# A change to a kernel

A Trainium2 kernel in Tile for eight cores. Each change is traced through the code before it is run; then its result is given, and at the end why.

## The inputs

From the reference program:

~~~python
D_MODEL = 1024
BATCH = 1
SEQ = 256
DEPTH = 1
DEC_BATCH = 1
DEC_SEQ = 512
PAST_LEN = 128
HEAD_DIM = 64
A_GROUPS = 4
A_WIDTH = A_GROUPS * HEAD_DIM
CHUNK = 128
B_HEADS = 4
B_WIDTH = B_HEADS * 2 * HEAD_DIM
C_HEADS = 4
C_WIDTH = C_HEADS * HEAD_DIM
MIX_WIDTH = A_WIDTH + B_WIDTH + C_WIDTH
IN_WIDTH = 2 * A_WIDTH + 3 * B_WIDTH + 3 * C_WIDTH
GRID_W = 64
NA_ROWS_MAX = 8
NA_COLS = 16
RPB_ROWS = 2 * NA_ROWS_MAX - 1
RPB_COLS = 2 * NA_COLS - 1
D_FF = ((8 * D_MODEL // 3 + 255) // 256) * 256
DEEPNORM_ALPHA = (2 * DEPTH) ** 0.25
DEEPNORM_BETA = (8 * DEPTH) ** -0.25
LN_EPS = 1e-5
Q_BLOCK = 128
kernel_name = 'hybrid_gmlp_diffattn_natten_encoder'
_first_inputs = setup_float32
_narrow_inputs = setup_float32
~~~

The reference program's inputs, by name, type and shape, before any split over the cores:

~~~text
x_prompt: bfloat16 [1, 256, 1024]
x_sample: bfloat16 [1, 512, 1024]
w_in: bfloat16 [1, 1024, 2816]
w_out: bfloat16 [1, 1024, 1024]
a_ln_g: bfloat16 [1, 256]
a_ln_b: bfloat16 [1, 256]
a_w_s: bfloat16 [1, 4, 128, 128]
a_b_s: bfloat16 [1, 4, 128]
b_lambda_q1: bfloat16 [1, 64]
b_lambda_k1: bfloat16 [1, 64]
b_lambda_q2: bfloat16 [1, 64]
b_lambda_k2: bfloat16 [1, 64]
b_subln_g: bfloat16 [1, 128]
c_rpb: bfloat16 [1, 4, 15, 31]
w_gate: bfloat16 [1, 1024, 2816]
w_up: bfloat16 [1, 1024, 2816]
w_down: bfloat16 [1, 2816, 1024]
ln_g: bfloat16 [1, 2, 1024]
ln_b: bfloat16 [1, 2, 1024]
~~~

## The kernel

This version passes the check below. Lines that stand in the diff are not repeated here, as marked.

~~~python
import numpy as np
from concourse import mybir
# ... lines 3 to 11 stand in the diff
ALPHA = 2.0 ** 0.25
EPS = 1e-5
def input_shard_spec():
    return {
        "x_prompt": (None, "core_a", None),
        "x_sample": (None, "core_a", None),
        "w_gate": (None, None, HG),
        "w_up": (None, None, HG),
        "a_ln_g": (None, HG),
        "a_ln_b": (None, HG),
        "a_w_s": (None, HG, None, None),
# ... lines 23 to 46 stand in the diff
    res = {}
    masks = [get_dma_mask_from_physical(src, d) for d in dsts]
    for i in sorted(range(len(dsts)), key=lambda i: bin(masks[i]).count("1")):
        mine = [e for e in range(16) if (masks[i] & free) >> e & 1][:per]
        m = sum(1 << e for e in mine)
# ... lines 52 to 138 stand in the diff
        dve.memset(ones1[:], 1.0 / 128)
        onesf = T([64, 128], F32, "onesf")
# ... lines 141 to 148 stand in the diff
        stR = T([128, 4, 6], F32, "stR")
        mR = T([128, 2, 4, 96], BF, "mR")
        x1R = T([128, 4, 8, 96], BF, "x1R")
        hR = [T([128, 4, 2, 96], BF, f"hR{i}") for i in range(2)]
# ... lines 153 to 160 stand in the diff
                    base = arm.logical - me
                    yield me, [logical_to_physical_core_id(base + r, arm.node_id_4, trn_type="TRN2") for r in range(8)]
            def send(me, ph, lst, sem, masks=None):
                ms = masks or split_mask(ph[me], [ph[r] for r, _, _ in lst])
                tr = []
                for (r, dst, src), m in zip(lst, ms):
                    pa = PhysicalAddress.from_phys(ph[r])
                    tr.append(bass.RemoteDMATransfer(dma_engine_mask=m, srcs=[src], dsts=[bass.Dst(dst, rid=pa.rid, pnc=pa.pnc, write_sem=sem.sem)]))
                cc.remote_dma_fused(tr)
            xT = T([128, 8, 384], BF, "xT")
            for t in range(3):
                ps = PS(BF)
                for k in range(8):
                    pe.transpose(ps[:, k * 128:k * 128 + 128], x[:, t, k * 128:k * 128 + 128], ident[:])
                v = ps[:].rearrange("p (k n) -> p k n", k=8)
                dve.tensor_copy(out=xT[:, 0:4, t * 128:t * 128 + 128], in_=v[:, 0:4, :])
                act.copy(out=xT[:, 4:8, t * 128:t * 128 + 128], in_=v[:, 4:8, :])
            xres = T([128, 8, 96], BF, "xres")
            pool_e.tensor_copy(out=xres[:], in_=xT[:, :, bass.ds(hg * 96, 96)])
            def proj(col, n=128):
                ps = PS()
                for k in range(8):
                    pe.matmul(ps[:n, 0:384], lhsT=wi[:, k, col:col + n], rhs=xT[:, k, :], start=k == 0, stop=k == 7)
                return ps
            kB = T([128, 384], BF, "kB")
            ps = proj(0)
            dve.tensor_copy(out=kB[:], in_=ps[:, 0:384])
            qC = T([64, 384], BF, "qC")
            kC = T([64, 384], BF, "kC")
            ps = proj(128)
            act.copy(out=kC[:], in_=ps[64:128, 0:384])
            dve.tensor_copy(out=qC[:], in_=ps[0:64, 0:384])
            for me, ph in arms():
                m = get_dma_mask_from_physical(ph[me], ph[me ^ 4])
                es = [e for e in range(16) if m >> e & 1]
                a, b = sum(1 << e for e in es[0::2]), sum(1 << e for e in es[1::2])
                send(me, ph, [(me ^ 4, kvp[:], kB[:]), (me ^ 4, kcp[:], kC[:])], sk, [a, b])
            cc.wait_inc(sk, 8, acquire=[kvp[:], kcp[:]])
            vO = T([128, 3, 192], BF, "vO")
            u = T([128, 3, 64], F32, "u")
            vg = T([128, 3, 64], F32, "vg")
            st = T([128, 6], F32, "st")
            junk = T([128, 64], F32, "junk")
            for t in range(3):
                ps = PS()
                for k in range(8):
# ... lines 207 to 224 stand in the diff
            cols = T([128, 38], F32, "cols")
            dve.tensor_copy(out=cols[:], in_=ps[:, 0:38])
            wsT = T([128, 128], BF, "wsT")
            dve.tensor_copy(out=wsT[:], in_=ps[:, 128:256])
            g08 = T([128, 1], F32, "g08")
            dve.tensor_scalar(out=g08[:], in0=cols[:, 32:33], scalar1=0.8, scalar2=None, op0=ALU.mult)
            lp = T([64, 2], F32, "lp")
            dve.tensor_tensor(out=lp[:, 0:1], in0=cols[0:64, 34:35], in1=cols[0:64, 35:36], op=ALU.mult)
            dve.tensor_tensor(out=lp[:, 1:2], in0=cols[0:64, 36:37], in1=cols[0:64, 37:38], op=ALU.mult)
            ps = PS()
            pe.matmul(ps[:, 0:2], lhsT=onesf[:], rhs=lp[:], start=True, stop=True)
            el = T([128, 2], F32, "el")
            act.activation(out=el[:], in_=ps[:, 0:2], func=ACT.Exp)
# ... lines 238 to 264 stand in the diff
            dve.tensor_tensor(out=vg[:], in0=vg[:], in1=gab[:, 0:1, :].to_broadcast([128, 3, 64]), op=ALU.mult)
            dve.tensor_tensor(out=vln[:], in0=vg[:], in1=gab[:, 1:2, :].to_broadcast([128, 3, 64]), op=ALU.add)
            ps = PS()
            pe.matmul(ps[:, 0:192], lhsT=wsT[:], rhs=vln[:].rearrange("p t c -> p (t c)"), start=True, stop=True)
            aO = T([128, 3, 64], BF, "aO")
            dve.scalar_tensor_tensor(out=aO[:].rearrange("p t c -> p (t c)"), in0=ps[:, 0:192], scalar=cols[:, 33:34], in1=u[:].rearrange("p t c -> p (t c)"), op0=ALU.add, op1=ALU.mult)
            mixB = T([128, 384], BF, "mixB")
            mixCA = T([128, 384], BF, "mixCA")
            ps = PS(BF)
# ... lines 274 to 318 stand in the diff
                    pe.matmul(psT[:, kc], lhsT=pr[b][:, kc], rhs=dg[b][:], start=True, stop=False)
                    pe.matmul(psT[:, kc], lhsT=pr[b + 1][:, kc], rhs=dg[b + 1][:], start=False, stop=True)
                tB = aT[(a & 1) * 2]
                dve.tensor_copy(out=tB[:, 0:2 * n], in_=psT[:, 0:2 * n])
                psT = PS()
                for kb in range(nb):
                    kc = slice(kb * 128, kb * 128 + 128)
# ... lines 326 to 391 stand in the diff
            sg = [T([128, 384], BF, f"sg{i}") for i in range(2)]
            def up(col):
                ps = PS()
                for k in range(8):
                    pe.matmul(ps[:, 0:384].rearrange("p (s n) -> p s n", s=4), lhsT=wgu[:, k, col:col + 128], rhs=x1R[:, :, k, :], start=k == 0, stop=k == 7)
                return ps
            for m in range(6):
                s_ = sg[m % 2]
                if m < 5:
# ... lines 401 to 411 stand in the diff
                        g = me & 4
                        send(me, ph, [(g + r, hR[b][:, me & 3], hB[b][:, r]) for r in range(4)], (sh0, sh1)[b])
                    cc.wait_inc((sh0, sh1)[b], 16, acquire=[hR[b][:]])
            for me, ph in arms():
                g = me & 4
                q = me & 3
                ms = split_mask(ph[me], [ph[g + r] for r in range(4)])
# ... lines 419 to 448 stand in the diff
~~~

## The check

Each version is built for the chip and then run in the instruction-level simulator with its race detector on. The run must end, and the outputs must be finite and agree with the reference within bounds. A version can fail by a data race, a semaphore race, a deadlock, NaN or inf, wrong values, a read of memory that it has not written, or a refusal by the build. The simulator fills memory that was never written with NaN and refuses most reads of bytes that still belong to an earlier tile. Tile gives a tile its slot at its first write; tiles of one tag take their slots in the order in which the code first writes them, while other ready work may be reordered; a deadlock over slots is found when the kernel is built. The race detector takes semaphore waits and drains, with what follows from them, as order. Queue order serves between TensorE's matmuls and transposes, except in the row-tile case below; on another engine it does not order a compute instruction's write after an earlier compute instruction's read, whatever the distance. It also counts as data races, when nothing orders them, two engines on one PSUM bank and 32-partition quadrant, reads included; two matmuls from different row tiles of one tiling mode into one bank and quadrant; and two Pool instructions in which different Q7 cores both read or both write the same 16 partitions, the cores being counted from each operand's start partition. A wait on an engine's compute instruction covers its earlier compute instructions. Most reads of SBUF or PSUM bytes last written under another tensor's name are refused, padding included.

## Change 1, to the kernel above

~~~diff
--- before.py
+++ after.py
@@ -3,9 +3,12 @@
 import concourse.bass as bass
 from concourse.libnrt import PhysicalAddress, get_dma_mask_from_physical, logical_to_physical_core_id
 NARMS = 128
+NCONST = 200
 BF = mybir.dt.bfloat16
 F32 = mybir.dt.float32
 U32 = mybir.dt.uint32
+I32 = mybir.dt.int32
+NWARM = 9
 ACT = mybir.ActivationFunctionType
 ALU = mybir.AluOpType
 HG = ("core_b", "hbm")
@@ -23,24 +26,19 @@
         "a_b_s": (None, HG, None),
         "c_rpb": (None, HG, None, None),
     }
-def alibi_table():
-    p = np.arange(128)[:, None]
-    tab = np.zeros((8, 128, 1024), np.float32)
+def const_table():
+    p = np.arange(128)
+    q = p % 64
+    st = np.clip(q - 8, 0, 48)[:, None]
+    k = np.arange(64)[None, :]
+    tab = np.zeros((8, 128, NCONST), np.float32)
+    tab[:, :, 0:64] = np.where((k >= st) & (k < st + 16), 0.0, -1e30)
+    tab[:, :, 64:192] = 8.0 * np.eye(128)[::-1]
     for r in range(8):
         s, h = r // 4, r % 4
         f = -8.0 * 2.0 ** (-2.0 * (h + 1))
-        c = np.arange(384)[None, :]
-        tab[r, :, 0:384] = f * np.abs(128 + p - c)
-        tab[r, :, 384:768] = f * np.abs(256 * (2 * s - 1) + 128 + p - c)
-        c = np.arange(128)[None, :]
-        tab[r, :, 768:896] = f * np.abs(p - c)
-        tab[r, :, 896:1024] = f * np.abs(128 * (2 * s - 1) + p - c)
+        tab[r, :, 192:197] = [-f, f, f * (2 * s - 1), 256 * f, 128 * f]
     return tab
-def window_mask():
-    q = np.arange(128) % 64
-    st = np.clip(q - 8, 0, 48)[:, None]
-    k = np.arange(64)[None, :]
-    return np.where((k >= st) & (k < st + 16), 0.0, -1e30).astype(np.float32)
 def split_mask(src, dsts):
     free = 0xFFFF
     per = 16 // len(dsts)
@@ -52,87 +50,111 @@
         free &= ~m
         res[i] = m
     return [res[i] for i in range(len(dsts))]
+def gather_masks(src, dst, n):
+    m = get_dma_mask_from_physical(src, dst)
+    es = [e for e in range(16) if m >> e & 1]
+    return [sum(1 << e for e in es[i::n]) for i in range(n)]
 def kernel(tc, ins, outs):
     nc = tc.nc
     sp, act, dve, pe, pool_e = nc.sync, nc.scalar, nc.vector, nc.tensor, nc.gpsimd
-    pid = sp.partition_id()
-    hh = pid % 4
-    ss = pid // 4
-    pidg = pool_e.partition_id()
-    hg = pidg % 4
-    ident_d = nc.inline_tensor(np.eye(128, dtype=np.float32))
-    flip_d = nc.inline_tensor((8.0 * np.eye(128)[::-1]).astype(np.float32))
-    mask_d = nc.inline_tensor(window_mask())
-    alibi_d = nc.inline_tensor(alibi_table())
+    const_d = nc.inline_tensor(const_table())
     scr = nc.dram_tensor("rpb_scr", [3, 384], BF)
+    SYNC = mybir.DependencyInfo(mybir.DependencyClass.Sync, mybir.DependencyReason.DATA)
+    def gate(dma, ev):
+        tc.add_manual_dep(dma.ins, ev.ins.name, SYNC)
     with tc.sbuf_pool(name="sb", bufs=1) as pool, tc.psum_pool(name="pp", bufs=8) as pp:
         def T(shape, dt, name):
             return pool.tile(shape, dt, name=name, tag=name)
         def PS(dt=F32):
             return pp.tile([128, 512 if dt == F32 else 1024], dt, name="ps", tag="ps")
-        identf = T([128, 128], F32, "identf")
-        sp.dma_start(out=identf[:], in_=ident_d[:])
         x = T([128, 3, 1024], BF, "x")
         sp.dma_start(out=x[:, 0, :], in_=ins["x_prompt"][0])
-        sp.dma_start(out=x[:, 1:3, :], in_=ins["x_sample"][0].rearrange("(a p) f -> p a f", p=128))
+        act.dma_start(out=x[:, 1:3, :], in_=ins["x_sample"][0].rearrange("(a p) f -> p a f", p=128))
+        pid = sp.partition_id()
+        hh = pid % 4
+        ss = pid // 4
+        warm = T([128, 512], BF, "warm")
+        dve.memset(warm[:].bitcast(U32), 0)
+        rrow = T([1, 3, 384], BF, "rrow")
+        dve.memset(rrow[:].bitcast(U32), 0)
+        i0 = T([128, 384], F32, "i0")
+        pool_e.iota(i0[:], pattern=[[-1, 384]], base=128, channel_multiplier=1, allow_small_or_imprecise_dtypes=True)
+        ident = T([128, 128], BF, "ident")
+        dve.tensor_scalar(out=ident[:], in0=i0[:, 128:256], scalar1=0.0, scalar2=None, op0=ALU.is_equal)
+        pswarm = PS()
+        for i in range(NWARM):
+            pe.matmul(pswarm[:], lhsT=warm[:, 0:128], rhs=warm[:], start=True, stop=True)
         win = ins["w_in"][0].rearrange("(k p) f -> p k f", p=128)
         wi = T([128, 8, 704], BF, "wi")
-        o = 0
-        for off, n in [(1024, 128), (2048, 64), (2304, 64), (1536, 128), (2560, 64), (0, 64), (256, 64), (512, 128)]:
-            sp.dma_start(out=wi[:, :, o:o + n], in_=win[:, :, bass.ds(hh * n + off, n)])
-            o += n
-        flipf = T([128, 128], F32, "flipf")
-        act.dma_start(out=flipf[:], in_=flip_d[:])
-        maskc = T([128, 64], F32, "maskc")
-        act.dma_start(out=maskc[:], in_=mask_d[:])
-        ws = T([128, 128], BF, "ws")
-        act.dma_start(out=ws[:], in_=ins["a_w_s"][0, 0])
-        rows = T([38, 128], BF, "rows")
-        dve.memset(rows[:], 0.0)
-        act.dma_start(out=rows[0:16, :], in_=ins["ln_g"][0].rearrange("n (k p) -> (n k) p", p=128))
-        act.dma_start(out=rows[16:32, :], in_=ins["ln_b"][0].rearrange("n (k p) -> (n k) p", p=128))
-        act.dma_start(out=rows[32:33, :], in_=ins["b_subln_g"][:])
-        act.dma_start(out=rows[33:34, :], in_=ins["a_b_s"][0])
-        for i, nm in enumerate(["b_lambda_q1", "b_lambda_k1", "b_lambda_q2", "b_lambda_k2"]):
-            act.dma_start(out=rows[34 + i:35 + i, 0:64], in_=ins[nm][:])
-        gab = T([128, 2, 64], BF, "gab")
-        for i, nm in enumerate(["a_ln_g", "a_ln_b"]):
-            act.dma_start(out=gab[:, i, :], in_=ins[nm][:].partition_broadcast(128) if False else
-                          bass.AP(ins[nm][:].tensor, offset=ins[nm][:].offset, ap=[[0, 128], [1, 64]]))
-        rrow = T([1, 3, 384], BF, "rrow")
-        dve.memset(rrow[:], 0.0)
+        win4 = ins["w_in"][0]
+        def wload(o, off, n, cnt=1, stride=0):
+            for c in range(cnt):
+                sp.dma_start(out=wi[:, :, o + c * n:o + c * n + n], in_=win[:, :, bass.ds(hh * n + off + c * stride, n)])
+        wload(0, 1024, 128)
+        wload(128, 2048, 64, 2, 256)
+        cst = T([128, NCONST], F32, "cst")
+        sp.dma_start(out=cst[:], in_=const_d[bass.ds(pid, 1)].rearrange("a p f -> (a p) f"))
         rp = ins["c_rpb"][0]
         sp.dma_start(out=rrow[:, 0, 64:64 + 217], in_=rp[0:1, 4:11, :].rearrange("a d c -> a (d c)"))
         sp.dma_start(out=rrow[:, 1, 64:64 + 217].rearrange("a (d c) -> a d c", d=7), in_=rp[0:1, bass.ds((1 - ss) * 8, 7), :])
         sp.dma_start(out=rrow[:, 2, 64:64 + 93].rearrange("a (d c) -> a d c", d=3), in_=rp[0:1, bass.ds((2 - ss) * 4, 3), :])
+        wload(256, 1536, 128)
+        wload(384, 2560, 64)
+        wload(448, 0, 64, 2, 256)
+        wload(576, 512, 128)
         sp.dma_start(out=scr[:].rearrange("w f -> (w f)").rearrange("(a f) -> a f", a=1), in_=rrow[:].rearrange("a w f -> a (w f)"))
+        ws = T([128, 128], BF, "ws")
+        sp.dma_start(out=ws[:], in_=ins["a_w_s"][0, 0])
+        gab = T([128, 2, 64], BF, "gab")
+        for i, nm in enumerate(["a_ln_g", "a_ln_b"]):
+            sp.dma_start(out=gab[:, i, :], in_=bass.AP(ins[nm][:].tensor, offset=ins[nm][:].offset, ap=[[0, 128], [1, 64]]))
+        rows = T([38, 128], BF, "rows")
+        dve.memset(rows[:], 0.0)
+        for i, nm in enumerate(["b_lambda_q1", "b_lambda_k1", "b_lambda_q2", "b_lambda_k2"]):
+            sp.dma_start(out=rows[34 + i:35 + i, 0:64], in_=ins[nm][:])
+        sp.dma_start(out=rows[33:34, :], in_=ins["a_b_s"][0])
+        sp.dma_start(out=rows[32:33, :], in_=ins["b_subln_g"][:])
         trev = T([128, 3, 6, 64], BF, "trev")
         for qb in range(2):
             for w in range(3):
                 sp.dma_start(out=trev[64 * qb:64 * qb + 64, w], in_=bass.AP(scr[:].tensor, offset=w * 384 + 16 + 31 * qb, ap=[[1, 64], [31, 6], [1, 64]]))
-        ali = T([128, 1024], F32, "ali")
-        sp.dma_start(out=ali[:], in_=alibi_d[bass.ds(pid, 1)].rearrange("a p f -> (a p) f"))
+        sp.dma_start(out=rows[0:16, :], in_=ins["ln_g"][0].rearrange("n (k p) -> (n k) p", p=128))
+        sp.dma_start(out=rows[16:32, :], in_=ins["ln_b"][0].rearrange("n (k p) -> (n k) p", p=128))
         wo = T([128, 2, 4, 1024], BF, "wo")
         wo_d = ins["w_out"][0]
-        sp.dma_start(out=wo[0:64, 1], in_=wo_d[768:1024].rearrange("(r p) f -> p r f", p=64))
-        sp.dma_start(out=wo[64:128, 1], in_=wo_d[0:256].rearrange("(r p) f -> p r f", p=64))
-        sp.dma_start(out=wo[:, 0], in_=wo_d[256:768].rearrange("(r p) f -> p r f", p=128))
         wgu = T([128, 8, 1408], BF, "wgu")
         wg_d = ins["w_gate"][0].rearrange("(k p) f -> p k f", p=128)
         wu_d = ins["w_up"][0].rearrange("(k p) f -> p k f", p=128)
-        sp.dma_start(out=wgu[:, :, 0:704], in_=wg_d)
-        sp.dma_start(out=wgu[:, :, 768:1408], in_=wu_d[:, :, 0:640])
-        sp.dma_start(out=wgu[:, :, 704:768], in_=wu_d[:, :, 640:704])
         wd = T([128, 22, 1024], BF, "wd")
         wd_d = ins["w_down"][0].rearrange("(r f) d -> r f d", r=4)
+        bulk = [
+            (wo[0:64, 1], wo_d[768:1024].rearrange("(r p) f -> p r f", p=64)),
+            (wo[64:128, 1], wo_d[0:256].rearrange("(r p) f -> p r f", p=64)),
+            (wo[:, 0], wo_d[256:768].rearrange("(r p) f -> p r f", p=128)),
+            (wgu[:, 0:4, 0:704], wg_d[:, 0:4]),
+            (wgu[:, 4:8, 0:704], wg_d[:, 4:8]),
+            (wgu[:, :, 704:768], wu_d[:, :, 640:704]),
+            (wgu[:, 0:4, 768:1408], wu_d[:, 0:4, 0:640]),
+            (wgu[:, 4:8, 768:1408], wu_d[:, 4:8, 0:640]),
+        ]
         for m in range(5):
-            sp.dma_start(out=wd[:, 4 * m:4 * m + 4, :], in_=wd_d[:, 128 * m:128 * m + 128, :].rearrange("r p d -> p r d"))
+            for r in range(0, 4, 2):
+                bulk.append((wd[:, 4 * m + r:4 * m + r + 2, :], wd_d[r:r + 2, 128 * m:128 * m + 128, :].rearrange("r p d -> p r d")))
         for r in range(4):
-            sp.dma_start(out=wd[64 * (r & 1):64 * (r & 1) + 64, 20 + r // 2, :], in_=wd_d[r, 640:704, :])
-        ident = T([128, 128], BF, "ident")
-        dve.tensor_copy(out=ident[:], in_=identf[:])
+            bulk.append((wd[64 * (r & 1):64 * (r & 1) + 64, 20 + r // 2, :], wd_d[r, 640:704, :]))
+        def load_bulk(n, ev):
+            for _ in range(n):
+                o_, i_ = bulk.pop(0)
+                d = sp.dma_start(out=o_, in_=i_)
+                gate(d, ev)
         flip = T([128, 128], BF, "flip")
-        dve.tensor_copy(out=flip[:], in_=flipf[:])
+        dve.tensor_copy(out=flip[:], in_=cst[:, 64:192])
+        maskc = cst[:, 0:64]
+        ali = T([128, 1408], F32, "ali")
+        dve.tensor_scalar(out=ali[:, 0:384], in0=i0[:], scalar1=cst[:, 192:193], scalar2=None, op0=ALU.mult)
+        dve.scalar_tensor_tensor(out=ali[:, 0:384], in0=i0[:], scalar=cst[:, 193:194], in1=ali[:, 0:384], op0=ALU.mult, op1=ALU.min)
+        dve.tensor_scalar(out=ali[:, 384:768], in0=i0[:], scalar1=cst[:, 194:195], scalar2=cst[:, 195:196], op0=ALU.mult, op1=ALU.add)
+        dve.tensor_scalar(out=ali[:, 768:896], in0=i0[:, 128:256], scalar1=cst[:, 194:195], scalar2=cst[:, 196:197], op0=ALU.mult, op1=ALU.add)
         onesk = T([128, 128], BF, "onesk")
         dve.memset(onesk[:], 1.0 / 1024)
         ones1 = T([128, 128], BF, "ones1")
@@ -141,8 +163,10 @@
         dve.memset(onesf[:], 1.0)
         eps = T([128, 1], F32, "eps")
         dve.memset(eps[:], EPS)
-        fin = T([96, 8, 1024], BF, "fin")
+        fin = T([128, 6, 1024], BF, "fin")
         pool_e.memset(fin[:].bitcast(U32), 0)
+        pidg = pool_e.partition_id()
+        hg = pidg % 4
         kvp = T([128, 384], BF, "kBp")
         kcp = T([64, 384], BF, "kCp")
         vp = T([128, 3, 192], BF, "vp")
@@ -153,8 +177,8 @@
         hR4 = T([128, 4, 96], BF, "hR4")
         hR5 = T([128, 2, 96], BF, "hR5")
         shared = [kvp[:], kcp[:], vp[:], stR[:], mR[:], x1R[:], hR[0][:], hR[1][:], hR4[:], hR5[:], fin[:]]
-        with tc.collective(replica_groups=[list(range(8))], shared_outs=shared, sems=10) as cc:
-            sk, sv, sst, smc, smb, sx1, sh0, sh1, sh2, sf = cc.sems
+        with tc.collective(replica_groups=[list(range(8))], shared_outs=shared, sems=11) as cc:
+            sk, sv, sst, smc, smb, sx1, sh0, sh1, sh2, sf0, sf1 = cc.sems
             def arms():
                 for arm in tc.SwitchCoreId([mybir.EngineType.Pool], n=NARMS):
                     me = arm.logical % 8
@@ -207,18 +231,18 @@
                     pe.matmul(ps[:, 0:320], lhsT=xT[:, k, t * 128:t * 128 + 128], rhs=wi[:, k, 256:576], start=k == 0, stop=k == 7)
                 act.activation(out=vg[:, t, :], in_=ps[:, 256:320], func=ACT.Gelu_apprx_tanh, accum_out=st[:, t:t + 1])
                 act.activation(out=u[:, t, :], in_=ps[:, 192:256], func=ACT.Gelu_apprx_tanh)
-                dve.tensor_copy(out=vO[:, t, :], in_=ps[:, 0:192])
+                vev = dve.tensor_copy(out=vO[:, t, :], in_=ps[:, 0:192])
                 dve.tensor_tensor_reduce(out=junk[:], in0=vg[:, t, :], in1=vg[:, t, :], scale=1.0, scalar=0.0, op0=ALU.mult, op1=ALU.add, accum_out=st[:, 3 + t:4 + t])
             for me, ph in arms():
+                g = me & 4
                 send(me, ph, [(me ^ 4, vp[:], vO[:])], sv)
+                send(me, ph, [(g + r, stR[:, me & 3, :], st[:]) for r in range(4)], sst)
             cc.wait_inc(sv, 8, acquire=[vp[:]])
-            for me, ph in arms():
-                g = me & 4
-                send(me, ph, [(g + r, stR[:, me & 3, :], st[:]) for r in range(4)], sst)
             cc.wait_inc(sst, 16, acquire=[stR[:]])
             qB = T([128, 384], BF, "qB")
             ps = proj(576)
             act.copy(out=qB[:], in_=ps[:, 0:384])
+            load_bulk(5, vev)
             ps = PS(BF)
             pe.transpose(ps[:, 0:38], rows[:], ident[0:38, 0:38])
             pe.transpose(ps[:, 128:256], ws[:], ident[:])
@@ -238,27 +262,26 @@
             nlam = T([128, 1], F32, "nlam")
             dve.tensor_tensor(out=nlam[:], in0=el[:, 1:2], in1=el[:, 0:1], op=ALU.subtract)
             dve.tensor_scalar(out=nlam[:], in0=nlam[:], scalar1=-0.2, scalar2=None, op0=ALU.add)
-            tb = T([128, 2, 384], F32, "tb")
-            tbp = T([128, 2, 128], F32, "tbp")
+            tb = T([128, 1408], F32, "tb")
             for w in range(3):
                 ps = PS()
-                pe.matmul(ps[:, 0:384], lhsT=flip[:], rhs=trev[:, w].rearrange("p e c -> p (e c)"), start=True, stop=True)
-                v = ps[:, 0:384].rearrange("p (e c) -> p e c", c=64)
-                if w < 2:
-                    dve.tensor_tensor(out=tb[:, w].rearrange("p (e c) -> p e c", c=64), in0=v, in1=maskc[:].unsqueeze(1).to_broadcast([128, 6, 64]), op=ALU.add)
-                if w == 0:
-                    dve.tensor_copy(out=tbp[:, 0], in_=tb[:, 0, 128:256])
-                if w == 2:
-                    dve.tensor_tensor(out=tbp[:, 1].rearrange("p (e c) -> p e c", c=64), in0=v[:, 0:2], in1=maskc[:].unsqueeze(1).to_broadcast([128, 2, 64]), op=ALU.add)
+                ne = 6 if w < 2 else 2
+                pe.matmul(ps[:, 0:64 * ne], lhsT=flip[:], rhs=trev[:, w, 0:ne].rearrange("p e c -> p (e c)"), start=True, stop=True)
+                dve.tensor_tensor(out=tb[:, w * 384:w * 384 + 64 * ne].rearrange("p (e c) -> p e c", c=64), in0=ps[:, 0:64 * ne].rearrange("p (e c) -> p e c", c=64), in1=maskc.unsqueeze(1).to_broadcast([128, ne, 64]), op=ALU.add)
             tot = T([128, 6], F32, "tot")
             dve.tensor_reduce(out=tot[:], in_=stR[:].rearrange("p r c -> p c r"), axis=mybir.AxisListType.X, op=ALU.add)
             dve.tensor_scalar(out=tot[:], in0=tot[:], scalar1=1.0 / 256, scalar2=None, op0=ALU.mult)
             msq = T([128, 3], F32, "msq")
             dve.tensor_tensor(out=msq[:], in0=tot[:, 0:3], in1=tot[:, 0:3], op=ALU.mult)
             dve.tensor_tensor(out=msq[:], in0=tot[:, 3:6], in1=msq[:], op=ALU.subtract)
+            dve.tensor_scalar(out=msq[:], in0=msq[:], scalar1=EPS, scalar2=None, op0=ALU.add)
             rsA = T([128, 3], F32, "rsA")
-            act.activation(out=rsA[:], in_=msq[:], func=ACT.Ln, bias=eps[:])
-            act.activation(out=rsA[:], in_=rsA[:], func=ACT.Exp, scale=-0.5)
+            tA = T([128, 3], F32, "tA")
+            dve.tensor_scalar(out=rsA[:].bitcast(I32), in0=msq[:].bitcast(I32), scalar1=-0.5, scalar2=1597463007.0, op0=ALU.mult, op1=ALU.add)
+            for it in range(3):
+                dve.tensor_tensor(out=tA[:], in0=rsA[:], in1=rsA[:], op=ALU.mult)
+                dve.scalar_tensor_tensor(out=tA[:], in0=tA[:], scalar=-0.5, in1=msq[:], op0=ALU.mult, op1=ALU.mult)
+                dve.scalar_tensor_tensor(out=rsA[:], in0=tA[:], scalar=1.5, in1=rsA[:], op0=ALU.add, op1=ALU.mult)
             for t in range(3):
                 dve.tensor_scalar(out=vg[:, t, :], in0=vg[:, t, :], scalar1=tot[:, t:t + 1], scalar2=rsA[:, t:t + 1], op0=ALU.subtract, op1=ALU.mult)
             vln = T([128, 3, 64], BF, "vln")
@@ -274,45 +297,55 @@
             for t in range(3):
                 pe.transpose(ps[0:64, t * 128:t * 128 + 128], aO[:, t, :], ident[:])
             dve.tensor_copy(out=mixCA[64:128, :], in_=ps[0:64, 0:384])
-            psOB = PS()
-            psOC = PS()
+            psO = {}
             sb = [T([128, 512], F32, f"sb{i}") for i in range(6)]
             pr = [T([128, 512], BF, f"pr{i}") for i in range(6)]
             aT = [T([128, 512], BF, f"aT{i}") for i in range(4)]
             dg = [T([128, 128], BF, f"dg{i}") for i in range(6)]
-            mx = T([128, 9], F32, "mx")
             nm = T([128, 9], F32, "nm")
             rs = T([128, 9], F32, "rs")
             rc = T([128, 9], F32, "rc")
-            alt = ali[:, 0:768].rearrange("p (w c) -> p w c", w=2)
-            alp = ali[:, 768:1024].rearrange("p (w c) -> p w c", w=2)
-            for a in (1, 2, 0):
+            sq = T([128, 384], BF, "sq")
+            def bias(t, a, n, off):
+                if a == 0:
+                    return t[:, 128:1408].rearrange("p (w c) -> p w c", c=640)[:, :, 0:128]
+                return t[:, 0:768].rearrange("p (w c) -> p w c", w=2)[:, :, off:off + 256]
+            def scores(a):
                 n = 128 if a == 0 else 256
                 qs = slice(a * 128, a * 128 + 128)
                 ks = slice(0, 128) if a == 0 else slice(128, 384)
+                out = []
                 for j in range(3):
-                    i = a * 3 + j
-                    jj = (a & 1) * 3 + j
                     ps = PS()
                     if j == 2:
                         lhs, own, peer = qC[:, qs], kC[:, ks], kcp[:, ks]
-                        bias = tbp[:] if a == 0 else tb[:, :, (4 - 2 * a) * 64:(4 - 2 * a) * 64 + 256]
                     else:
                         c = slice(64 * j, 64 * j + 64)
                         lhs, own, peer = qB[c, qs], kB[c, ks], kvp[c, ks]
-                        bias = alp if a == 0 else alt[:, :, (2 - a) * 128:(2 - a) * 128 + 256]
                     pe.matmul(ps[:, 0:n], lhsT=lhs, rhs=own, start=True, stop=True)
                     pe.matmul(ps[:, n:2 * n], lhsT=lhs, rhs=peer, start=True, stop=True)
-                    dve.tensor_tensor_reduce(out=sb[jj][:, 0:2 * n].rearrange("p (w c) -> p w c", w=2), in0=ps[:, 0:2 * n].rearrange("p (w c) -> p w c", w=2), in1=bias, scale=1.0, scalar=-3e38, op0=ALU.add, op1=ALU.max, accum_out=mx[:, i:i + 1])
-                    dve.tensor_scalar(out=nm[:, i:i + 1], in0=mx[:, i:i + 1], scalar1=-0.125, scalar2=None, op0=ALU.mult)
-                    act.activation(out=pr[jj][:, 0:2 * n], in_=sb[jj][:, 0:2 * n], func=ACT.Exp, bias=nm[:, i:i + 1], scale=0.125, accum_out=rs[:, i:i + 1])
+                    out.append(ps)
+                return out
+            def soft(a, pss):
+                n = 128 if a == 0 else 256
+                b = (a & 1) * 3
+                for j in range(3):
+                    i = a * 3 + j
+                    bi = bias(tb, a, n, (4 - 2 * a) * 64) if j == 2 else bias(ali, a, n, (2 - a) * 128)
+                    dve.tensor_tensor_reduce(out=sb[b + j][:, 0:2 * n].rearrange("p (w c) -> p w c", w=2), in0=pss[j][:, 0:2 * n].rearrange("p (w c) -> p w c", w=2), in1=bi, scale=-0.125, scalar=3e38, op0=ALU.add, op1=ALU.min, accum_out=nm[:, i:i + 1])
+                    act.activation(out=pr[b + j][:, 0:2 * n], in_=sb[b + j][:, 0:2 * n], func=ACT.Exp, bias=nm[:, i:i + 1], scale=-1.0, accum_out=rs[:, i:i + 1])
+                for j in range(3):
+                    i = a * 3 + j
                     dve.reciprocal(out=rc[:, i:i + 1], in_=rs[:, i:i + 1])
                     if j == 1:
-                        dve.tensor_scalar(out=dg[jj][:], in0=ident[:], scalar1=rc[:, i:i + 1], scalar2=nlam[:], op0=ALU.mult, op1=ALU.mult)
+                        pool_e.tensor_scalar(out=dg[b + j][:], in0=ident[:], scalar1=rc[:, i:i + 1], scalar2=nlam[:], op0=ALU.mult, op1=ALU.mult)
                     else:
-                        dve.tensor_scalar(out=dg[jj][:], in0=ident[:], scalar1=rc[:, i:i + 1], scalar2=None, op0=ALU.mult)
+                        pool_e.tensor_scalar(out=dg[b + j][:], in0=ident[:], scalar1=rc[:, i:i + 1], scalar2=None, op0=ALU.mult)
+            def mixv(a):
+                n = 128 if a == 0 else 256
                 b = (a & 1) * 3
                 nb = n // 64
+                qs = slice(a * 128, a * 128 + 128)
                 psT = PS()
                 for kb in range(nb):
                     kc = slice(kb * 128, kb * 128 + 128)
@@ -326,66 +359,89 @@
                     pe.matmul(psT[:, kc], lhsT=pr[b + 2][:, kc], rhs=dg[b + 2][:], start=True, stop=True)
                 tC = aT[(a & 1) * 2 + 1]
                 act.copy(out=tC[:, 0:2 * n], in_=psT[:, 0:2 * n])
+                if not psO:
+                    psO["B"], psO["C"] = PS(), PS()
                 vt = [vO[:, 0], vp[:, 0]] if a == 0 else [vO[:, 1], vO[:, 2], vp[:, 1], vp[:, 2]]
                 for kb in range(nb):
                     kc = slice(kb * 128, kb * 128 + 128)
-                    pe.matmul(psOC[0:64, qs], lhsT=vt[kb][:, 128:192], rhs=tC[:, kc], start=kb == 0, stop=kb == nb - 1)
+                    pe.matmul(psO["B"][:, qs], lhsT=vt[kb][:, 0:128], rhs=tB[:, kc], start=kb == 0, stop=kb == nb - 1)
                 for kb in range(nb):
                     kc = slice(kb * 128, kb * 128 + 128)
-                    pe.matmul(psOB[:, qs], lhsT=vt[kb][:, 0:128], rhs=tB[:, kc], start=kb == 0, stop=kb == nb - 1)
-            dve.tensor_copy(out=mixCA[0:64, :], in_=psOC[0:64, 0:384])
+                    pe.matmul(psO["C"][0:64, qs], lhsT=vt[kb][:, 128:192], rhs=tC[:, kc], start=kb == 0, stop=kb == nb - 1)
+                act.activation(out=sq[:, qs], in_=psO["B"][:, qs], func=ACT.Square)
+            s1 = scores(1)
+            s2 = scores(2)
+            soft(1, s1)
+            mixv(1)
+            soft(2, s2)
+            s0 = scores(0)
+            mixv(2)
+            soft(0, s0)
+            mixv(0)
+            act.preload_act_table(ACT.Sqrt)
+            ev = dve.tensor_copy(out=mixCA[0:64, :], in_=psO["C"][0:64, 0:384])
             for me, ph in arms():
                 g = me & 4
                 send(me, ph, [(g + r, mR[:, 1, me & 3, :], mixCA[:, r * 96:r * 96 + 96]) for r in range(4)], smc)
             cc.wait_inc(smc, 16, acquire=[mR[:, 1]])
-            sq = T([128, 384], BF, "sq")
-            act.activation(out=sq[:], in_=psOB[:, 0:384], func=ACT.Square)
-            ps = PS()
-            pe.matmul(ps[:, 0:384], lhsT=ones1[:], rhs=sq[:], start=True, stop=True)
+            psR = PS()
+            pe.matmul(psR[:, 0:384], lhsT=ones1[:], rhs=sq[:], start=True, stop=True)
             rsB = T([128, 384], F32, "rsB")
-            act.activation(out=rsB[:], in_=ps[:, 0:384], func=ACT.Ln, bias=eps[:])
-            act.activation(out=rsB[:], in_=rsB[:], func=ACT.Exp, scale=-0.5)
-            dve.scalar_tensor_tensor(out=mixB[:], in0=psOB[:, 0:384], scalar=g08[:], in1=rsB[:], op0=ALU.mult, op1=ALU.mult)
+            rsq = T([128, 384], F32, "rsq")
+            for c in (slice(0, 192), slice(192, 384)):
+                act.activation(out=rsB[:, c], in_=psR[:, c], func=ACT.Sqrt, bias=eps[:])
+                dve.reciprocal(out=rsq[:, c], in_=rsB[:, c])
+                ev = dve.scalar_tensor_tensor(out=mixB[:, c], in0=psO["B"][:, c], scalar=g08[:], in1=rsq[:, c], op0=ALU.mult, op1=ALU.mult)
             for me, ph in arms():
                 g = me & 4
                 send(me, ph, [(g + r, mR[:, 0, me & 3, :], mixB[:, r * 96:r * 96 + 96]) for r in range(4)], smb)
             cc.wait_inc(smb, 16, acquire=[mR[:, 0]])
+            load_bulk(3, ev)
             def resid_ln(pss, res, n, outt):
                 z = T([128, 8, 96], BF, f"z{n}")
                 zq = T([128, 8, 96], BF, f"zq{n}")
+                ps = PS()
                 for b in range(2):
-                    zb = z[:, 4 * b:4 * b + 4].rearrange("p k n -> p (k n)")
-                    dve.scalar_tensor_tensor(out=zb, in0=res[:, 4 * b:4 * b + 4].rearrange("p k n -> p (k n)"), scalar=ALPHA, in1=pss[b][:, 0:384], op0=ALU.mult, op1=ALU.add)
-                    act.activation(out=zq[:, 4 * b:4 * b + 4].rearrange("p k n -> p (k n)"), in_=zb, func=ACT.Square)
-                ps = PS()
-                for k in range(8):
-                    pe.matmul(ps[:, 0:96], lhsT=onesk[:], rhs=z[:, k], start=k == 0, stop=k == 7)
-                for k in range(8):
-                    pe.matmul(ps[:, 96:192], lhsT=onesk[:], rhs=zq[:, k], start=k == 0, stop=k == 7)
+                    for c in range(2):
+                        k0 = 4 * b + 2 * c
+                        zb = z[:, k0:k0 + 2].rearrange("p k n -> p (k n)")
+                        dve.scalar_tensor_tensor(out=zb, in0=res[:, k0:k0 + 2].rearrange("p k n -> p (k n)"), scalar=ALPHA, in1=pss[b][:, 192 * c:192 * c + 192], op0=ALU.mult, op1=ALU.add)
+                        act.activation(out=zq[:, k0:k0 + 2].rearrange("p k n -> p (k n)"), in_=zb, func=ACT.Square)
+                        for k in (k0, k0 + 1):
+                            pe.matmul(ps[:, 0:96], lhsT=onesk[:], rhs=z[:, k], start=k == 0, stop=k == 7, skip_group_check=True)
+                        for k in (k0, k0 + 1):
+                            pe.matmul(ps[:, 96:192], lhsT=onesk[:], rhs=zq[:, k], start=False, stop=k == 7, skip_group_check=True)
                 mean = T([128, 96], BF, f"mean{n}")
-                dve.tensor_copy(out=mean[:], in_=ps[:, 0:96])
                 m2 = T([128, 96], F32, f"m2{n}")
                 act.activation(out=m2[:], in_=ps[:, 0:96], func=ACT.Square)
+                dve.tensor_copy(out=mean[:], in_=ps[:, 0:96])
                 dve.tensor_tensor(out=m2[:], in0=ps[:, 96:192], in1=m2[:], op=ALU.subtract)
-                act.activation(out=m2[:], in_=m2[:], func=ACT.Ln, bias=eps[:])
+                act.activation(out=m2[:], in_=m2[:], func=ACT.Sqrt, bias=eps[:])
                 rstd = T([128, 96], BF, f"rstd{n}")
-                act.activation(out=rstd[:], in_=m2[:], func=ACT.Exp, scale=-0.5)
                 dve.tensor_tensor(out=z[:], in0=z[:], in1=mean[:].unsqueeze(1).to_broadcast([128, 8, 96]), op=ALU.subtract)
-                dve.tensor_tensor(out=z[:], in0=z[:], in1=rstd[:].unsqueeze(1).to_broadcast([128, 8, 96]), op=ALU.mult)
-                for k in range(8):
-                    dve.tensor_scalar(out=outt[:, k], in0=z[:, k], scalar1=cols[:, 8 * n + k:8 * n + k + 1], scalar2=cols[:, 16 + 8 * n + k:17 + 8 * n + k], op0=ALU.mult, op1=ALU.add)
+                with nc.allow_low_precision("normalised output is bf16"):
+                    dve.reciprocal(out=rstd[:], in_=m2[:])
+                for c in range(2):
+                    dve.tensor_tensor(out=z[:, 4 * c:4 * c + 4], in0=z[:, 4 * c:4 * c + 4], in1=rstd[:].unsqueeze(1).to_broadcast([128, 4, 96]), op=ALU.mult)
+                    for k in range(4 * c, 4 * c + 4):
+                        g_, b_ = cols[:, 8 * n + k:8 * n + k + 1], cols[:, 16 + 8 * n + k:17 + 8 * n + k]
+                        if k % 4 == 3 or k == 6:
+                            dve.tensor_scalar(out=outt[:, k], in0=z[:, k], scalar1=g_, scalar2=b_, op0=ALU.mult, op1=ALU.add)
+                        else:
+                            act.activation(out=outt[:, k], in_=z[:, k], func=ACT.Identity, scale=g_, bias=b_)
             pss = [PS(), PS()]
-            for step in range(8):
-                idx, r = 1 - step // 4, step % 4
-                for m in range(8):
-                    c = (m % 4) * 96
-                    pe.matmul(pss[m // 4][:, c:c + 96], lhsT=wo[:, idx, r, m * 128:m * 128 + 128], rhs=mR[:, idx, r, :], start=step == 0 and m % 4 == 0, stop=step == 7, skip_group_check=True)
+            for idx in (1, 0):
+                for b in range(2):
+                    for r in range(4):
+                        for m in range(4):
+                            pe.matmul(pss[b][:, m * 96:m * 96 + 96], lhsT=wo[:, idx, r, (4 * b + m) * 128:(4 * b + m) * 128 + 128], rhs=mR[:, idx, r, :], start=idx == 1 and r == 0 and m == 0, stop=idx == 0 and r == 3, skip_group_check=True)
             x1 = T([128, 8, 96], BF, "x1")
             resid_ln(pss, xres, 0, x1)
             for me, ph in arms():
                 g = me & 4
                 send(me, ph, [(g + r, x1R[:, me & 3], x1[:]) for r in range(4)], sx1)
             cc.wait_inc(sx1, 16, acquire=[x1R[:]])
+            act.preload_act_table(ACT.Silu)
             hB = [T([128, 4, 2, 96], BF, f"hB{i}") for i in range(2)]
             h4 = T([128, 4, 96], BF, "h4")
             h5 = T([64, 4, 96], BF, "h5")
@@ -401,11 +457,15 @@
                     pg, pu = up(128 * m), up(768 + 128 * m)
                     act.activation(out=s_[:], in_=pg[:, 0:384], func=ACT.Silu)
                     dst = hB[m // 2][:, :, m % 2, :] if m < 4 else h4[:]
-                    dve.tensor_tensor(out=dst, in0=pu[:, 0:384].rearrange("p (s n) -> p s n", s=4), in1=s_[:].rearrange("p (s n) -> p s n", s=4), op=ALU.mult)
+                    ev = dve.tensor_tensor(out=dst, in0=pu[:, 0:384].rearrange("p (s n) -> p s n", s=4), in1=s_[:].rearrange("p (s n) -> p s n", s=4), op=ALU.mult)
                 else:
                     pg = up(640)
                     act.activation(out=s_[0:64, :], in_=pg[0:64, 0:384], func=ACT.Silu)
                     dve.tensor_tensor(out=h5[:], in0=pg[64:128, 0:384].rearrange("p (s n) -> p s n", s=4), in1=s_[0:64, :].rearrange("p (s n) -> p s n", s=4), op=ALU.mult)
+                if m == 0:
+                    load_bulk(6, ev)
+                if m == 2:
+                    load_bulk(len(bulk), ev)
                 if m in (1, 3):
                     b = m // 2
                     for me, ph in arms():
@@ -419,30 +479,38 @@
                 send(me, ph, [(g + r, hR4[:, q, :], h4[:, r]) for r in range(4)], sh2, ms)
                 send(me, ph, [(g + r, hR5[64 * (q & 1):64 * (q & 1) + 64, q // 2, :], h5[:, r]) for r in range(4)], sh2, ms)
             cc.wait_inc(sh2, 32, acquire=[hR4[:], hR5[:]])
+            act.preload_act_table(ACT.Sqrt)
             pss = [PS(), PS()]
             order = [(hR[m // 2][:, r, m % 2, :], 4 * m + r) for m in range(4) for r in range(4)]
             order += [(hR4[:, r, :], 16 + r) for r in range(4)] + [(hR5[:, q, :], 20 + q) for q in range(2)]
-            for step, (rhs, kt) in enumerate(order):
-                for m in range(8):
-                    c = (m % 4) * 96
-                    pe.matmul(pss[m // 4][:, c:c + 96], lhsT=wd[:, kt, m * 128:m * 128 + 128], rhs=rhs, start=step == 0 and m % 4 == 0, stop=step == 21, skip_group_check=True)
+            for part in (order[:16], order[16:]):
+                for b in range(2):
+                    for rhs, kt in part:
+                        for m in range(4):
+                            pe.matmul(pss[b][:, m * 96:m * 96 + 96], lhsT=wd[:, kt, (4 * b + m) * 128:(4 * b + m) * 128 + 128], rhs=rhs, start=kt == 0 and m == 0, stop=kt == 21, skip_group_check=True)
             yT = T([128, 8, 96], BF, "yT")
             resid_ln(pss, x1, 1, yT)
-            ps = PS(BF)
-            for k in range(8):
-                pe.transpose(ps[0:96, k * 128:k * 128 + 128], yT[:, k], ident[:])
             y = T([96, 1024], BF, "y")
-            dve.tensor_copy(out=y[:, 0:512], in_=ps[0:96, 0:512])
-            act.copy(out=y[:, 512:1024], in_=ps[0:96, 512:1024])
-            for me, ph in arms():
-                send(me, ph, [(0, fin[:, me, :], y[:])], sf)
+            for c in range(2):
+                ps = PS(BF)
+                for k in range(4):
+                    pe.transpose(ps[0:96, k * 128:k * 128 + 128], yT[:, 4 * c + k], ident[:])
+                dve.tensor_copy(out=y[:, c * 512:c * 512 + 256], in_=ps[0:96, 0:256])
+                act.copy(out=y[:, c * 512 + 256:c * 512 + 512], in_=ps[0:96, 256:512])
+            for me, ph in arms():
+                h, s_ = me & 3, me >> 2
+                runs = {0: [(0, 96, 0, 0)], 1: [(0, 32, 0, 96), (32, 64, 1, 0)], 2: [(0, 64, 1, 64), (64, 32, 2, 0)], 3: [(0, 96, 2, 32)]}[h]
+                for c in range(2):
+                    cs = slice(512 * c, 512 * c + 512)
+                    lst = []
+                    for y0, n, t, p0 in runs:
+                        t_ = s_ if t == 0 else 1 + 2 * s_ + t
+                        lst.append((0, fin[p0:p0 + n, t_, cs], y[y0:y0 + n, cs]))
+                    send(me, ph, lst, (sf0, sf1)[c], gather_masks(ph[me], ph[0], len(lst)))
                 if me == 0:
-                    cc.wait_inc(sf, 4 * 16 + 4 * 8, acquire=[fin[:]])
-        for s in range(2):
-            o0, o1 = outs[0][0], outs[1][0]
-            b0, b1 = s * 128, s * 256
-            sp.dma_start(out=o0[b0:b0 + 96, :], in_=fin[:, 4 * s, :])
-            act.dma_start(out=o0[b0 + 96:b0 + 128, :], in_=fin[0:32, 4 * s + 1, :])
-            sp.dma_start(out=o1[b1:b1 + 64, :], in_=fin[32:96, 4 * s + 1, :])
-            act.dma_start(out=o1[b1 + 64:b1 + 160, :], in_=fin[:, 4 * s + 2, :])
-            sp.dma_start(out=o1[b1 + 160:b1 + 256, :], in_=fin[:, 4 * s + 3, :])
+                    for c in range(2):
+                        cc.wait_inc((sf0, sf1)[c], 4 * 16 + 4 * 8, acquire=[fin[:, :, 512 * c:512 * c + 512]])
+        for c in range(2):
+            cs = slice(512 * c, 512 * c + 512)
+            sp.dma_start(out=outs[0][0, :, cs].rearrange("(t p) f -> p t f", p=128), in_=fin[:, 0:2, cs])
+            act.dma_start(out=outs[1][0, :, cs].rearrange("(t p) f -> p t f", p=128), in_=fin[:, 2:6, cs])
~~~

### Trace

1. Hunks in order.
   - Constants: one table `tab` [8,128,200], `NWARM`, `I32`.
   - `gather_masks` splits one engine mask over n transfers.
   - Loads: moved between queues; `ident` from an iota; `pswarm` in tag "ps"; `ali` [128,1408] computed; bulk weights in a list gated by `add_manual_dep`.
   - `fin` becomes [128,6,1024]; sems 10 to 11.
   - The `sv` and `sst` sends share one arm.
   - `tb` merged to [128,1408]; `rsA` by an integer guess and Newton steps.
   - Attention split into `scores`, `soft`, `mixv`; `dg` on Pool; scale sign flipped.
   - `rsB`, `rstd` by Sqrt and reciprocal; `resid_ln` interleaves two groups in one bank.
   - Output projections reordered by bank; the final gather goes in two halves on `sf0`, `sf1`.

2. Constants. `i0` = 128 + p − c. Columns 128:256 give p − j, so `is_equal` 0.0 is the identity. Table columns: mask 0:64, flip 64:192, five scalars 192:197. For `ali[:, 0:384]`: first −f·i0, then min(f·i0, −f·i0); with f < 0 this is f·|i0|. For the peer, i0 lies in −255..255. At s=1 the old f·|256+i0| equals f·i0+256f; at s=0, f·|−256+i0| is −f·i0+256f. Both are `scalar1=cst[:, 194:195]`, `scalar2=cst[:, 195:196]`. Columns 768:896 use p − c and 128f alike, where |p−c| ≤ 127. The values match the old table.

3. Does `bias` read the unwritten columns 896:1408 for a=0? `t[:, 128:1408]` viewed as c=640 and cut to `0:128` touches 128:256 and 768:896 only. In `ali` the first is f·|p−j|, the old own table. In `tb`, w=2 writes 768:896 with `ne` = 2, the old `tbp[:, 1]`, and 128:256 is the old `tbp[:, 0]`. For a=1 `ali` reads 128:384 of each w, for a=2 0:256. No unwritten byte is read.

4. Loads. `wi` by `wload`: 0←1024, 128←2048, 192←2304, 256←1536, 384←2560, 448←0, 512←256, 576←512; same as the old list. `rows`, `rrow` and `warm` get their memsets before their DMAs or reads in the code, under their own names; 1152 and 512 bf16 elements view evenly as U32. `scr` is written ahead of the `trev` reads, as a traced dependency.

5. Bulk. The list has 8 + 10 + 4 = 22 entries. `load_bulk(5, vev)` covers `wo` and the gate half of `wgu`; `load_bulk(3, ev)` the rest of `wgu`; then 6 and 8 for `wd`. `wo` is read by the projection after the first call, `wgu` by `up` after the second, `wd` after the m==2 call. Can a gate form a cycle? `vev` needs `wi` and `x`, the mixB event needs attention inputs, and the m=0 and m=2 events need `wgu`; each was queued on SP before the gated DMA and needs no gated data later than itself. No cycle arises.

6. Combined `sv`/`sst` sends. Both read finished `vO` and `st`; different semaphores; waits of 8 and 16 follow the arm. A peer mask yields 8 increments (wait 8), four senders of 4 yield 16. The removed wait between them guarded only `vp`, still acquired before `mixv`.

7. `rsA`. The guess is 1597463007 − 0.5·bits in fp32; rounding near 1e9 costs about 64 units, harmless. Steps: tA = y², tA = −0.5·tA·msq, y = (tA+1.5)·y, three times. EPS is added to `msq` first. The bitcasts stay within one tensor. Finite and accurate.

8. Softmax. `scale=-0.125`, min from 3e38: sb = −0.125(s+b), nm = −0.125·max; Exp(−sb + nm) is the old exponent. A masked entry becomes 1.25e29, exp of its negative is 0. In0 is PSUM, in1 SBUF, so one PSUM tensor input. `pool_e.tensor_scalar` takes `ident`, `rc`, `nlam`, all SBUF; every one starts at partition 0, so each Q7 core keeps its own 16 partitions.

9. PSUM slots, 8. s1 takes 3, s2 3, psT two: eight. `psO["B"]` needs a release: s1 is freed by `soft(1)`, which needs no later PSUM tile. `psO["C"]` takes another s1 slot. s0's three can take the last s1 slot and the two psT slots, freed by the `tB` and `tC` copies. `mixv(2)` psT tiles can take s2 slots after `soft(2)`. Then s0 is freed by `soft(0)`. Every wait points backwards in code order. `pswarm` has no reader, and a slot reuse by K=128 work follows on TensorE's own queue. Buffers: a=2 and a=0 both use b=0, and `soft(0)` comes after `mixv(2)`'s reads of `pr[0..2]`.

10. `psO` accumulation. Each block a starts with `start=kb == 0`, clearing the bank's bits; earlier blocks are complete, and their data remain. ACT's Square of `psO["B"][:, qs]` shares the bank with the next block's matmuls; both are in one tile, and within a tile Tile serializes a same-bank pair of two engines. The score tiles use row tile 0 or 64, but each bank gets only one row tile while live.

11. `resid_ln`: do the zq matmuls, all `start=False`, accumulate stale data? The first z matmul, k=0, has start. The Trainium skill's PSUM page says first_mm clears bits over the whole 2 KiB bank on written quadrants, so columns 96:192 are clear and the first zq matmul overwrites. Could a zq matmul be issued before it? It needs ACT's `zq`, which needs the same `z` slice, and both matmuls write one bank of one tile, where two TensorE instructions get queue order as traced, so the z matmul stands earlier. k runs 0..7 once; no second start. Afterwards `mean`, `m2` come from complete groups. The bf16 reciprocal is under `allow_low_precision`.

12. Projections. First: per bank b, start only at idx 1, r 0, m 0; other columns find clear bits. Down: start at kt 0, m 0 in the first part for each b; stop at kt 21; the second part holds kt 16 to 21. Totals 8 and 22 terms per column, right.

13. Gather. h=0: tokens 0..95 to prompt 0..95. h=1: 32 rows to partitions 96..127 of t=s, 64 to sample tile 2+2s from 0. h=2: 64 at 64..127 of 2+2s, then 32 at 0..31 of 3+2s. h=3: 96 at 32..127 of 3+2s. All rows are covered once, within 128 partitions. Increments: `gather_masks` partitions the whole mask, so each core posts 16 or 8 per half whatever the number of runs: 4·16+4·8 = 96 on each of `sf0`, `sf1`. Both halves are acquired before the output DMAs, and `fin` is memset on the other cores.

14. The unseen builder behaviour (`preload_act_table`, manual dependency form) gives no printed ground for refusal. Space: `fin` shrinks by 4096 bytes while new tiles add a few KiB; not near a limit by the printed tiles. The riskiest new access is the zq group sharing its bank with z, closed by `start=k == 0` on z issued ahead with its bank-wide clear. No fault was found; a pass is forecast.

Verdict before the run: it passes the check (chance of passing: 83 in 100).

### Result

The version was refused by the build.

~~~text
ValueError: Not enough space for pool "sb" with 208.65625 kb per partition, max_allocated=0 in MemoryType.SB. There was 207.8740234375 kb per partition left
Pool allocated at kernel.py:78
~~~

## Trying a fix

The message says that pool "sb" needs 208.65625 kb per partition while 207.8740234375 kb is left, about 801 bytes too much. Every `T(...)` has its own tag and `bufs=1`, so all tiles add up. Change 1 frees 4096 bytes in `fin`, 1280 in `identf`, `flipf`, `maskc` and 64 in `mx`. It adds 1536 in `ali`, 1536 in `tb` over the old `tb` and `tbp`, 1536 each in `i0` and `rsq`, 1024 in `warm`, 800 in `cst`, 32 in `tA`: 2560 net. A repair must supply 801 bytes. Columns 896:1408 of `ali` and `tb` hold no data and only shape the a == 0 view. The view over 0:1280 cut at 128:256 names the same columns, so both widths drop by 128, freeing 1024 bytes.

~~~diff
--- before.py
+++ after.py
@@ -151,5 +151,5 @@
         dve.tensor_copy(out=flip[:], in_=cst[:, 64:192])
         maskc = cst[:, 0:64]
-        ali = T([128, 1408], F32, "ali")
+        ali = T([128, 1280], F32, "ali")
         dve.tensor_scalar(out=ali[:, 0:384], in0=i0[:], scalar1=cst[:, 192:193], scalar2=None, op0=ALU.mult)
         dve.scalar_tensor_tensor(out=ali[:, 0:384], in0=i0[:], scalar=cst[:, 193:194], in1=ali[:, 0:384], op0=ALU.mult, op1=ALU.min)
@@ -263,5 +263,5 @@
             dve.tensor_tensor(out=nlam[:], in0=el[:, 1:2], in1=el[:, 0:1], op=ALU.subtract)
             dve.tensor_scalar(out=nlam[:], in0=nlam[:], scalar1=-0.2, scalar2=None, op0=ALU.add)
-            tb = T([128, 1408], F32, "tb")
+            tb = T([128, 1280], F32, "tb")
             for w in range(3):
                 ps = PS()
@@ -309,5 +309,5 @@
             def bias(t, a, n, off):
                 if a == 0:
-                    return t[:, 128:1408].rearrange("p (w c) -> p w c", c=640)[:, :, 0:128]
+                    return t[:, 0:1280].rearrange("p (w c) -> p w c", c=640)[:, :, 128:256]
                 return t[:, 0:768].rearrange("p (w c) -> p w c", w=2)[:, :, off:off + 256]
             def scores(a):
~~~

The pool total falls by 1.0 kb to 207.65625 kb, which leaves about 0.218 kb. The a == 0 view still reads 128:256 and 768:896, both written, and the views for a of 1 and 2 end at 768, so no value changes. The patch itself adds little risk. The remaining risk is a second fault that the space refusal hid, such as a race in the reordered attention, the gated loads or the split gather. Chance of passing: 80 in 100.

The patched version passed the check.

The run confirms that the narrower `ali` and `tb` fit the pool, and that no second fault was hidden behind the refusal; the patched version was not run on a chip. The patch cures the fault: it removes 1024 unused bytes, adds no order and gives up nothing of the change. About 223 bytes stay spare. The per-call names `f"z{n}"` and the like in `resid_ln` were another place to mend.

## Why change 1 failed

The rule that decides the case is the SBUF budget: in a pool with `bufs=1` and one tag per name, every tile holds its bytes throughout, so all of them together must fit. The Trainium skill's SBUF page gives about 208 KiB per partition as usable. Before the change, about 1759 spare bytes protected these lines, less than the change's net growth.

On a chip. The build refuses this version, so no program exists and nothing reaches a chip.

The trace in hindsight. Step 14 went wrong: "`fin` shrinks by 4096 bytes while new tiles add a few KiB; not near a limit by the printed tiles." No sum was formed. The printed shapes can all be added: `wd` 45056, `wgu` 22528, `wo` 16384, `fin` 12288, the six `sb` tiles together 12288, `wi` 11264, and so on. Even without rounding small tiles up to 32 bytes the total is 213364, above the 212992 bytes that 208 KiB makes.

Step 3 had noted that `bias` reads nothing in columns 896:1408, but did not count them: they cost 2048 bytes in each of `ali` and `tb`. In `resid_ln`, the five tiles named per call hold 3840 bytes twice.

Step 6 also misspoke of a "removed wait": `cc.wait_inc(sv, 8, acquire=[vp[:]])` stays and only moves behind the joined arm. That call holds no engine, so nothing was lost there. Step 5 says that every input of the gating events "was queued on SP", but the diff loads `x[:, 1:3, :]` with `act.dma_start`; that load waits on no gated DMA, so no cycle follows from it.

To carry over. When a change adds or widens SBUF tiles in a pool with `bufs=1` and one tag per name, add up every printed tile in bytes per partition, counting names such as `f"z{n}"` once per call, and compare the total with the roughly 208 KiB that is usable.
